# A change to a kernel

A Trainium2 kernel in Tile. Each change is traced through the code before it is run; then its result is given, and at the end why.

## The inputs

From the reference program:

~~~python
D_MODEL = 1024
BATCH = 1
SEQ = 512
DEPTH = 2
N_MIXERS = 2
EPS = 1e-6
LRU_WIDTH = 1280
LRU_BLOCKS = 10
LRU_BLOCK_W = LRU_WIDTH // LRU_BLOCKS
LRU_CONV = 4
LRU_C = 8.0
N_HEADS = 16
HEAD_DIM = 64
N_KV = 4
GROUP = N_HEADS // N_KV
N_BRANCH = 3
CMP_BLOCK = 32
CMP_STRIDE = 16
CMP_HIDDEN = 256
SEL_BLOCK = 64
N_SELECT = 8
WINDOW = 512
Q_BLOCK = 64
FORCED_BONUS = 1e4
NEG = -1e30
Q_COLS = N_HEADS * HEAD_DIM
KV_COLS = 2 * N_KV * HEAD_DIM
NSA_IN = Q_COLS + N_BRANCH * KV_COLS + N_BRANCH * N_HEADS
D_FF = 3072
FFN_CONV = 3
kernel_name = "hybrid_rglru_nsa_convffn"
_drawn_inputs = setup_inputs
def setup_inputs(seed: int = 0) -> dict:
    key = jax.random.key(seed)
    ks = iter(jax.random.split(key, 32))
    n_a = len(range(0, DEPTH, N_MIXERS))
    n_b = len(range(1, DEPTH, N_MIXERS))
    def nrm(shape, scale):
        return jax.random.normal(next(ks), shape, jnp.float32) * scale
    def gain(shape):
        return 1.0 + nrm(shape, 0.05)
    x = nrm((BATCH, SEQ, D_MODEL), 1.0)
    lru_norm_g = gain((n_a, D_MODEL))
    lru_w_in = nrm((n_a, D_MODEL, 2 * LRU_WIDTH), D_MODEL ** -0.5)
    lru_conv_w = nrm((n_a, LRU_CONV, LRU_WIDTH), LRU_CONV ** -0.5)
    lru_conv_b = nrm((n_a, LRU_WIDTH), 0.02)
    lru_gate_w = nrm((n_a, 2, LRU_BLOCKS, LRU_BLOCK_W, LRU_BLOCK_W), LRU_BLOCK_W ** -0.5)
    lru_gate_b = nrm((n_a, 2, LRU_WIDTH), 0.1)
    a_c = jax.random.uniform(next(ks), (n_a, LRU_WIDTH), jnp.float32, 0.9, 0.999)
    s = a_c ** (1.0 / LRU_C)
    lru_a_param = jnp.log(s) - jnp.log1p(-s)
    lru_w_out = nrm((n_a, LRU_WIDTH, D_MODEL), LRU_WIDTH ** -0.5)
    nsa_norm_g = gain((n_b, D_MODEL))
    nsa_w_in = nrm((n_b, D_MODEL, NSA_IN), D_MODEL ** -0.5)
    nsa_cmp_pos = nrm((n_b, 2, CMP_BLOCK, HEAD_DIM), 0.1)
    nsa_cmp_w1 = nrm((n_b, 2, CMP_BLOCK * HEAD_DIM, CMP_HIDDEN), (CMP_BLOCK * HEAD_DIM) ** -0.5)
    nsa_cmp_b1 = nrm((n_b, 2, CMP_HIDDEN), 0.02)
    nsa_cmp_w2 = nrm((n_b, 2, CMP_HIDDEN, HEAD_DIM), CMP_HIDDEN ** -0.5)
    nsa_w_out = nrm((n_b, Q_COLS, D_MODEL), Q_COLS ** -0.5)
    ffn_norm_g = gain((DEPTH, D_MODEL))
    ffn_w_in = nrm((DEPTH, D_MODEL, 2 * D_FF), D_MODEL ** -0.5)
    ffn_conv_w = nrm((DEPTH, FFN_CONV, D_FF), FFN_CONV ** -0.5)
    ffn_conv_b = nrm((DEPTH, D_FF), 0.02)
    ffn_w_out = nrm((DEPTH, D_FF, D_MODEL), D_FF ** -0.5)
    final_norm_g = gain((D_MODEL,))
    return {"x": x, "lru_norm_g": lru_norm_g, "lru_w_in": lru_w_in, "lru_conv_w": lru_conv_w,
            "lru_conv_b": lru_conv_b, "lru_gate_w": lru_gate_w, "lru_gate_b": lru_gate_b,
            "lru_a_param": lru_a_param, "lru_w_out": lru_w_out, "nsa_norm_g": nsa_norm_g,
            "nsa_w_in": nsa_w_in, "nsa_cmp_pos": nsa_cmp_pos, "nsa_cmp_w1": nsa_cmp_w1,
            "nsa_cmp_b1": nsa_cmp_b1, "nsa_cmp_w2": nsa_cmp_w2, "nsa_w_out": nsa_w_out,
            "ffn_norm_g": ffn_norm_g, "ffn_w_in": ffn_w_in, "ffn_conv_w": ffn_conv_w,
            "ffn_conv_b": ffn_conv_b, "ffn_w_out": ffn_w_out, "final_norm_g": final_norm_g}
def setup_inputs(seed=0):
    import zlib
    import numpy as np
    out = dict(_drawn_inputs(seed))
    spreads = {}
    factors = {'lru_gate_b': 3.014, 'nsa_norm_g': 2.73, 'nsa_cmp_b1': 8.0, 'ffn_conv_b': 3.863}
    for name, (base, spread) in spreads.items():
        noise = np.random.default_rng([zlib.crc32(name.encode()), seed]).standard_normal(out[name].shape)
        drawn = base * np.exp(spread * noise) if base else spread * noise
        out[name] = __import__('jax').numpy.asarray(drawn.astype(out[name].dtype))
    for name, factor in factors.items():
        out[name] = (out[name] * factor).astype(out[name].dtype)
    return out
~~~

## The kernel

This version passes the check below. Parts that the changes do not touch are left out, as marked.

~~~python
from contextlib import ExitStack
import numpy as np
import concourse.bass as bass
import concourse.bacc as bacc
import concourse.tile as tile
from concourse import mybir
from concourse.bass_utils import run_bass_kernel_spmd
F32 = mybir.dt.float32
F32R = mybir.dt.float32r
AF = mybir.ActivationFunctionType
ALU = mybir.AluOpType
AX = mybir.AxisListType
NEG = -1e30
NT = 512
KD = 8
NB = 10
NF = 24
DMA = 3
NP = 10
ORD = (3, 0, 2, 1)
BASE = 10
HP = 100
KA, DEF = 8, 5
FILL = ((-.1, .2), (.2, .5), (.66, .8), (.8, 1.), (1., 1.18), (1.18, 1.36), (1.36, 1.54), (1.68, 1.8),
        (1.8, 2.), (2., 2.25), (2.66, 2.8)) + ((2.3, 2.45), (2.45, 2.6)) + tuple(
            (2.8 + .19 * m, 2.99 + .19 * m) for m in range(6))
SLOPE = [2.0 ** (-0.5 * (h + 1)) for h in range(16)]
P_LRUG, P_NSAG, P_FFNG, P_FING = 0, 8, 16, 32
P_CW, P_CB, P_GB, P_AP = 40, 80, 90, 110
P_FW, P_FB = 120, 264
P_B1, P_POS = 312, 316
P_END = 380
C_ID, C_D, C_DC, C_SC, C_ROW, C_ONE, C_SL = 0, 128, 640, 768, 776, 777, 778
C_END = 794
def constants():
    c = np.zeros((128, C_END), np.float32)
    p = np.arange(128)[:, None]
    c[:, C_ID:C_ID + 128] = np.eye(128)
    d = np.arange(512)[None] - 384 - p
    c[:, C_D:C_D + 512] = np.where(d <= 0, d, NEG)
    for i in range(4):
        t = 128 * i + p
        j = np.arange(32)[None]
        dd = np.where((16 * j + 31 <= t) & (j < 31), 16 * j + 15.5 - t, NEG)
        c[:, C_DC + 32 * i:C_DC + 32 * i + 32] = dd
# ... lines 46 to 48 left out
    c[:, C_ROW] = np.arange(128) >= 31
    c[:, C_ONE] = 1.0
    c[:, C_SL:C_SL + 16] = SLOPE
    return c
class Trunk:
    def __init__(self, ctx, tc, a, stages):
        self.ctx, self.tc, self.a, self.stages = ctx, tc, a, stages
        self.nc = tc.nc
        nc = self.nc
        self.T, self.V, self.S, self.G = nc.tensor, nc.vector, nc.scalar, nc.gpsimd
        ep = lambda **k: ctx.enter_context(tc.tile_pool(**k))
        self.cp = ep(name="cp", bufs=1)
        self.wp = ep(name="wp", bufs=2)
        self.np_ = ep(name="np", bufs=2)
    def plan(self):
        a, w = self.a, []
        nsa = (0, 0)
        if "lru" in self.stages:
            gw = lambda n: (a["lru_gate"][n], 256, True)
            for n in range(NB):
                w.append((a["lru_in"][n], 1024, True))
                w.append((a["lru_in"][NB + n], 1024, True))
                if n > 0:
                    w.append(gw(n - 1))
            oa = [(a["lru_oa"][m], 128 * KA, True) for m in range(KD)]
            ob = [(a["lru_ob"][m], 128 * (NB - KA), True) for m in range(KD)]
            w += [gw(NB - 1)] + oa[:DEF] + ob[:DEF]
            for m in range(DEF, KD):
                w += [oa[m], ob[m]]
        for l in range(2):
            if l == 1 and "nsa" in self.stages:
                n0 = len(w)
                w += self.nsa_plan()
                nsa = (n0, len(w) + DMA)
            if f"ffn{l}" in self.stages:
                for f in range(NF):
                    w.append((a["ffn_in"][l, f], 1024, True))
                    w.append((a["ffn_in"][l, NF + f], 1024, True))
                for m in range(KD):
                    for c in range(3):
                        w.append((a["ffn_out"][l, m, c], 1024, True))
        self.ws, self.wi, self.wd, self.wsp = w, 0, 0, 0
        self.wraw, self.wt = {}, {}
        self.wx_in = lambda i: not nsa[0] <= i < nsa[1]
        self.spl = 2
    def wtile(self, i, dt, name):
        if i % 3 == 2 and self.wx_in(i):
            return self.wx.tile([128, 1024], dt, name=name + "x")
        return self.wp.tile([128, 1024], dt, name=name)
    def _dma(self, i):
        src, n, sp = self.ws[i]
        raw = self.wtile(i, F32, "wraw")
        self.nc.sync.dma_start(raw[:, :n], src)
        self.wraw[i] = raw
    def _split(self, i):
        src, n, sp = self.ws[i]
        raw = self.wraw.pop(i)
        hi = self.wtile(i, F32R, "whi")
        lo = self.wtile(i, F32R, "wlo")
        self.S.activation(hi[:, :n], raw[:, :n], AF.Copy)
        self.V.tensor_sub(lo[:, :n], raw[:, :n], hi[:, :n].bitcast(F32))
        self.wt[i] = (hi, lo)
    def w(self):
        i = self.wi
        self.wi += 1
        while self.wd < min(i + DMA, len(self.ws)):
            self._dma(self.wd)
            self.wd += 1
        while self.wsp < min(i + 1 + self.spl, len(self.ws)):
            with self.tc.high_priority(offset=HP):
                self._split(self.wsp)
            self.wsp += 1
        return self.wt.pop(i)
    def mm3(self, ps, wh, wl, xh, xl, first, last):
        mm = self.T.matmul
        mm(ps, wh, xh, start=first, stop=False)
        mm(ps, wh, xl, start=False, stop=False)
        mm(ps, wl, xh, start=False, stop=last)
    def proj(self, ps, w, xs, ks, nk=KD, M=128, off=0):
        hi, lo = w
        for j, k in enumerate(ks):
            xh, xl = xs[k]
            sl = slice(j * M, (j + 1) * M)
            self.mm3(ps, hi[:, sl], lo[:, sl], xh, xl, k == 0, k == nk - 1)
    def tact(self, out, in_, func, **k):
        ins = self.S.activation(out, in_, func, **k)
        ins = getattr(ins, "ins", ins)
        grp = {AF.Tanh: AF.Sigmoid}.get(func, func)
        if grp == self.tgrp:
            deps = [] if self.manual else self.tins[:1]
        else:
            deps, self.tins, self.tgrp = self.tins, [], grp
        for d in deps:
            self.tc.add_manual_dep(ins, d, mybir.DependencyInfo(
                mybir.DependencyClass.NoSync, mybir.DependencyReason.DATA), reason="table order")
        self.tins.append(ins.name)
    def norm_begin(self, gcol):
        self.gcol = gcol
        self.ssum = self.np_.tile([128, NT], F32, name="ssum", bufs=1)
        self.xs = [None] * KD
    def norm_add(self, k, split=True):
        if split:
            self.norm_split(k)
        self.norm_sq(k)
    def norm_split(self, k):
        x = self.x[k]
        g = self.prm[:, self.gcol + k:self.gcol + k + 1]
        xh = self.cp.tile([128, NT], F32R, name=f"xh{k}")
        xl = self.cp.tile([128, NT], F32R, name=f"xl{k}")
        self.S.activation(xh, x, AF.Copy, scale=g)
        self.V.scalar_tensor_tensor(xl, x, g, xh.bitcast(F32), op0=ALU.mult, op1=ALU.subtract)
        self.xs[k] = (xh, xl)
    def norm_sq(self, k):
        x = self.x[k]
        if k == 0:
            self.S.activation(self.ssum, x, AF.Square)
        else:
            sq = self.np_.tile([128, NT], F32, name="sq")
            self.S.activation(sq, x, AF.Square)
            self.V.tensor_add(self.ssum, self.ssum, sq)
    def norm_finish(self, newps):
        T, V = self.T, self.V
        for k in self.sqpend:
            self.norm_sq(k)
        self.sqpend = []
        ps = newps()
        for t in range(4):
            T.matmul(ps[:, t:t + 1], self.ssum[:, 128 * t:128 * t + 128],
                     self.cst[:, C_ONE:C_ONE + 1], start=True, stop=True)
        v = self.np_.tile([128, 4], F32, name="nv", bufs=1)
        V.tensor_scalar(v, ps[:, :4], 1.0 / 1024.0, 1e-6, op0=ALU.mult, op1=ALU.add)
        self.rtok = self.np_.tile([128, 4], F32, name="rtok", bufs=1)
        self.G.tensor_tensor(self.rtok, v, self.mhalf, op=ALU.pow)
    def norm_spread(self, newps):
        T = self.T
        ps = newps()
        for t in range(4):
            T.matmul(ps[:, 128 * t:128 * t + 128], self.rtok[:, t:t + 1].to_broadcast([128, 128]),
                     self.ident, start=True, stop=True)
        self.rbc = self.np_.tile([128, NT], F32, name="rbc", bufs=1)
        self.S.activation(self.rbc, ps, AF.Copy)
    def start(self):
        nc, a = self.nc, self.a
        self.prm = self.cp.tile([128, P_END], F32, name="prm")
        self.cst = self.cp.tile([128, C_END], F32, name="cst")
        self.x = [self.cp.tile([128, NT], F32, name=f"x{k}") for k in range(KD)]
        self.plan()
        self.tins, self.tgrp, self.manual = [], None, False
        self.mhalf = self.cp.tile([128, 4], F32, name="mhalf")
        self.V.memset(self.mhalf, -0.5)
        warm = self.cp.tile([128, 4], F32, name="warm")
        self.S.activation(warm, self.mhalf, AF.Copy)
        nc.scalar.dma_start(self.prm, a["prm"])
        for k in range(KD):
            nc.sync.dma_start(self.x[k], a["x"][k])
            if k in (0, 3):
                self._dma(self.wd)
                self.wd += 1
        nc.scalar.dma_start(self.cst, a["cst"])
        self.ident = self.cst[:, C_ID:C_ID + 128]
    def run(self):
        wx = ExitStack()
        extra = lambda: wx.enter_context(self.tc.tile_pool(name="wx", bufs=1))
        self.wx = extra()
        self.start()
        st = self.stages
        g0 = {"lru": P_LRUG, "ffn0": P_FFNG, "nsa": P_NSAG, "ffn1": P_FFNG + 8}
        seq = [s for s in ("lru", "ffn0", "nsa", "ffn1") if s in st]
        self.norm_begin(g0[seq[0]])
        self.sqpend = list(range(KD))
        for k in range(KD):
            self.norm_split(k)
            if k in (0, 4):
                self._split(self.wsp)
                self.wsp += 1
        for s, nx in zip(seq, seq[1:] + [None]):
            self.next_g = g0[nx] if nx else P_FING
            self.next_split = nx is not None
            if s == "lru":
                self.lru()
            elif s == "nsa":
                wx.close()
                self.spl = 1
                self.nsa()
                self.wx = extra()
                self.spl = 2
            else:
                self.ffn(int(s[-1]))
        if self.next_split or seq[-1][:3] != "ffn":
            with self.tc.tile_pool(name="fin_ps", bufs=2, space=bass.MemoryType.PSUM) as fp:
                for _ in self.final(slice(0, NT), lambda: fp.tile([128, NT], F32, name="acc")):
                    pass
        wx.close()
    def resid(self, m, ps, last=True):
        self.V.tensor_add(self.x[m], ps, self.x[m])
        if last:
            if m == 0:
                self.norm_begin(self.next_g)
            self.norm_add(m, self.next_split)
    def final(self, ts, newps, sq=None):
        T, V, prm = self.T, self.V, self.prm
        n = (ts.stop - ts.start) // 128
        parts = [self.ssum[:, ts]] + ([sq] if sq is not None else [])
        ps = newps()
        for t in range(n):
            for j, p in enumerate(parts):
                T.matmul(ps[:, t:t + 1], p[:, 128 * t:128 * t + 128], self.cst[:, C_ONE:C_ONE + 1],
                         start=(j == 0), stop=(j == len(parts) - 1))
        v = self.np_.tile([128, 4], F32, name="fv")
        V.tensor_scalar(v[:, :n], ps[:, :n], 1.0 / 1024.0, 1e-6, op0=ALU.mult, op1=ALU.add)
        rt = self.np_.tile([128, 4], F32, name="frt")
        self.G.tensor_tensor(rt[:, :n], v[:, :n], self.mhalf[:, :n], op=ALU.pow)
        yield
        ps = newps()
        for t in range(n):
            T.matmul(ps[:, 128 * t:128 * t + 128], rt[:, t:t + 1].to_broadcast([128, 128]),
                     self.ident, start=True, stop=True)
        for k in range(KD):
            x = self.x[k][:, ts]
            if "raw" not in self.stages:
                V.scalar_tensor_tensor(x, x, prm[:, P_FING + k:P_FING + k + 1], ps[:, :128 * n],
                                       op0=ALU.mult, op1=ALU.mult)
            (self.nc.scalar if k % 2 else self.nc.sync).dma_start(self.a["out"][k][:, ts], x)
    def lru(self):
        S, V, G, T, prm = self.S, self.V, self.G, self.T, self.prm
        with ExitStack() as s:
            hp = s.enter_context(self.tc.tile_pool(name="lru_h", bufs=1))
            p = s.enter_context(self.tc.tile_pool(name="lru_t", bufs=2))
            acc = s.enter_context(self.tc.tile_pool(name="lru_ps", bufs=6, space=bass.MemoryType.PSUM))
            col = lambda c: prm[:, c:c + 1]
            newacc = lambda: acc.tile([128, NT], F32, name="acc")
            py, px, pg = {}, {}, {}
            y, xc, xcs, r, ig, u, sq = {}, {}, {}, {}, {}, {}, {}
            hy = {}
            def project(d, n):
                d[n] = acc.tile([128, NT], F32, name="acc")
                self.proj(d[n], self.w(), self.xs, range(KD))
            def yev(n):
                y[n] = hp.tile([128, NT], F32R, name=f"hh{n}").bitcast(F32)
                V.tensor_mul(y[n], py[n], self.rbc)
            def conv(n):
                xr = p.tile([128, NT], F32, name="xr")
                V.tensor_mul(xr, px[n], self.rbc)
                xc[n] = p.tile([128, NT], F32, name="xc", bufs=3)
                S.activation(xc[n], xr, AF.Identity, scale=col(P_CW + 30 + n), bias=col(P_CB + n))
                for k in (2, 1, 0):
                    d = 3 - k
                    V.scalar_tensor_tensor(xc[n][:, d:], xr[:, :NT - d], col(P_CW + 10 * k + n),
                                           xc[n][:, d:], op0=ALU.mult, op1=ALU.add)
                ch = p.tile([128, NT], F32R, name="ch")
                cl = p.tile([128, NT], F32R, name="cl")
                S.activation(ch, xc[n], AF.Copy)
                V.tensor_sub(cl, xc[n], ch.bitcast(F32))
                xcs[n] = (ch, cl)
            def gate_mm(n):
                hi, lo = self.w()
                pg[n] = []
                for j in range(2):
                    ps = acc.tile([128, NT], F32, name="pg", bufs=2)
                    sl = slice(128 * j, 128 * j + 128)
                    self.mm3(ps, hi[:, sl], lo[:, sl], *xcs[n], True, True)
                    pg[n].append(ps)
            def gate_act(n):
                r[n] = hp.tile([128, NT], F32R, name=f"hl{n}").bitcast(F32)
                ig[n] = p.tile([128, NT], F32, name="ig", bufs=6)
                self.tact(r[n], pg[n][0], AF.Sigmoid, bias=col(P_GB + n))
                self.tact(ig[n], pg[n][1], AF.Sigmoid, bias=col(P_GB + 10 + n))
                u[n] = p.tile([128, NT], F32, name="u", bufs=6)
                self.tact(u[n], r[n], AF.Tanh, scale=self.sp[:, 0, n:n + 1])
                G.tensor_mul(ig[n], ig[n], xc[n])
            def exps(ns):
                for n in ns:
                    self.tact(r[n], r[n], AF.Exp, scale=self.sp[:, 1, n:n + 1])
            def sqrts(ns):
                for n in ns:
                    sq[n] = p.tile([128, NT], F32, name="sqr", bufs=5)
                    self.tact(sq[n], u[n], AF.Sqrt)
            def gelus(ns):
                for n in ns:
                    self.tact(y[n], y[n], AF.Gelu_apprx_tanh)
            def back1(n):
                V.scalar_tensor_tensor(u[n], r[n], 1.0, u[n], op0=ALU.add, op1=ALU.mult)
                S.activation(r[n], u[n], AF.Copy, scale=-1.0, bias=1.0)
                V.tensor_mul(ig[n], ig[n], sq[n])
            def back2(n):
                V.scalar_tensor_tensor(ig[n], r[n], 1.0, ig[n], op0=ALU.add, op1=ALU.mult)
                V.tensor_tensor_scan(u[n], r[n], ig[n], 0.0, op0=ALU.mult, op1=ALU.add)
                G.tensor_mul(u[n], u[n], y[n])
            def back3(n):
                hh = hp.tile([128, NT], F32R, name=f"hh{n}")
                hl = hp.tile([128, NT], F32R, name=f"hl{n}")
                S.activation(hh, u[n], AF.Copy)
                V.tensor_sub(hl, u[n], hh.bitcast(F32))
                hy[n] = (hh, hl)
            groups = [[n, n + 1] for n in range(0, NB, 2)]
            late = []
            def at(d, *fs):
                while len(late) <= d:
                    late.append([])
                late[d] += fs
            def tick():
                if late:
                    for f in late.pop(0):
                        f()
            def burst(ns):
                at(0, lambda: exps(ns))
                at(1, lambda: sqrts(ns))
                at(2, lambda: gelus(ns))
                for j, n in enumerate(ns):
                    at(2 + j, lambda n=n: back1(n))
                    at(3 + j, lambda n=n: back2(n))
                    at(4 + j, lambda n=n: back3(n))
            last = {g[-1]: g for g in groups}
            for n in range(NB):
                project(py, n)
                if n > 0:
                    conv(n - 1)
                if n > 1:
                    gate_act(n - 2)
                    if n - 2 in last:
                        burst(last[n - 2])
                tick()
                project(px, n)
                if n > 0:
                    gate_mm(n - 1)
                if n == 0:
                    self.norm_finish(newacc)
                    self.norm_spread(newacc)
                    self.sp = self.softplus(hp)
                yev(n)
                tick()
            def outp(ps, ks):
                hi, lo = self.w()
                for j, k in enumerate(ks):
                    sl = slice(j * 128, j * 128 + 128)
                    self.mm3(ps, hi[:, sl], lo[:, sl], *hy[k], k == 0, k == NB - 1)
            conv(NB - 1)
            gate_act(NB - 2)
            if NB - 2 in last:
                burst(last[NB - 2])
# ... lines 389 to 396 left out
            for m in range(DEF):
                po[m] = acc.tile([128, NT], F32, name="acc")
# ... lines 399 to 402 left out
            for m in range(DEF, KD):
                po[m] = acc.tile([128, NT], F32, name="acc")
# ... lines 405 to 407 left out
    def softplus(self, hp):
        V, S = self.V, self.S
        t = lambda nm: hp.tile([128, NB], F32, name="sp_" + nm)
        z, nz, mx, ab, ex = t("z"), t("nz"), t("mx"), t("ab"), t("ex")
        V.tensor_scalar(z, self.prm[:, P_AP:P_AP + NB], -1.0, None, op0=ALU.mult)
        V.tensor_scalar(mx, z, 0.0, None, op0=ALU.max)
        V.scalar_tensor_tensor(ab, z, -1.0, z, op0=ALU.mult, op1=ALU.max)
        self.tact(ex, ab, AF.Exp, scale=-1.0)
        d, q, q2, po = t("d"), t("q"), t("q2"), t("po")
        V.tensor_scalar(d, ex, 2.0, None, op0=ALU.add)
        V.reciprocal(d, d)
        V.tensor_mul(q, ex, d)
        V.tensor_mul(q2, q, q)
        V.tensor_scalar(po, q2, 2.0 / 17.0, 2.0 / 15.0, op0=ALU.mult, op1=ALU.add)
        for k in (13, 11, 9, 7, 5, 3, 1):
            V.tensor_mul(po, po, q2)
            V.tensor_scalar(po, po, 2.0 / k, None, op0=ALU.add)
        V.tensor_mul(po, po, q)
        V.tensor_add(po, po, mx)
        sp = hp.tile([128, 2, NB], F32, name="sp")
        V.tensor_scalar(sp[:, 0], po, 4.0, None, op0=ALU.mult)
        V.tensor_scalar(sp[:, 1], po, -8.0, None, op0=ALU.mult)
        return sp
    def ffn(self, l):
        S, V, prm = self.S, self.V, self.prm
        col = lambda c: prm[:, c:c + 1]
        with ExitStack() as s:
            hp = s.enter_context(self.tc.tile_pool(name=f"ffn_h{l}", bufs=1))
            p = s.enter_context(self.tc.tile_pool(name=f"ffn_t{l}", bufs=2))
            acc = s.enter_context(self.tc.tile_pool(name=f"ffn_ps{l}", bufs=8, space=bass.MemoryType.PSUM))
            h = []
            for f in range(NF):
                pa = acc.tile([128, NT], F32, name="acc")
                self.proj(pa, self.w(), self.xs, range(KD))
                newacc = lambda: acc.tile([128, NT], F32, name="acc")
                if f == 0:
                    self.norm_finish(newacc)
                pb = acc.tile([128, NT], F32, name="acc")
                self.proj(pb, self.w(), self.xs, range(KD))
                if f == 0:
                    self.norm_spread(newacc)
                ar = p.tile([128, NT], F32, name="ar")
                V.tensor_mul(ar, pa, self.rbc)
                t = p.tile([128, NT], F32, name="t")
                c = P_FW + 72 * l + f
# ... lines 453 to 458 left out
                b = p.tile([128, NT], F32, name="b")
                V.tensor_mul(b, pb, self.rbc)
                V.tensor_mul(b, b, t)
                hh = hp.tile([128, NT], F32R, name=f"fh{f}")
                hl = hp.tile([128, NT], F32R, name=f"fl{f}")
                S.activation(hh, b, AF.Copy)
                V.tensor_sub(hl, b, hh.bitcast(F32))
                h.append((hh, hl))
            for m in range(KD if self.next_split else KD - 1):
                ps = newacc()
                for c in range(3):
                    self.proj(ps, self.w(), h, range(8 * c, 8 * c + 8), nk=NF)
                self.resid(m, ps)
            if not self.next_split:
                m = KD - 1
                ws = [self.w() for c in range(3)]
                fin = iter(())
                for hf in range(2):
                    ts = slice(256 * hf, 256 * hf + 256)
                    hs = [(a[:, ts], b[:, ts]) for a, b in h]
                    ps = newacc()
                    for c in range(3):
                        self.proj(ps[:, :256], ws[c], hs, range(8 * c, 8 * c + 8), nk=NF)
                        next(fin, None)
                    V.tensor_add(self.x[m][:, ts], ps[:, :256], self.x[m][:, ts])
                    sq = self.np_.tile([128, NT], F32, name="sq")
                    S.activation(sq[:, :256], self.x[m][:, ts], AF.Square)
                    fin = self.final(ts, newacc, sq[:, :256])
                for _ in fin:
                    pass
    def nsa_plan(self):
        a = self.a
        i = lambda m: (a["nsa_in"][m], 1024, True)
        w = [i(m) for m in (8, 9, 10, 11)]
        w += [(a["nsa_v"][c], 1024, True) for c in range(4)]
        w += [(a["nsa_g"], 384, True)]
        w += [i(m) for m in (12, 14, 0, 1)]
        w += [i(m) for m in (2, 3, 13, 15, 4, 5, 6, 7)]
        w += [(a["nsa_out"][h, m], 512, True) for h in range(2) for m in range(KD)]
        return w
    def nsa(self):
        S, V, G, T, prm, cst = self.S, self.V, self.G, self.T, self.prm, self.cst
        tc, a = self.tc, self.a
        with ExitStack() as s:
            kp = s.enter_context(tc.tile_pool(name="nsa_k", bufs=1))
            qp = s.enter_context(tc.tile_pool(name="nsa_q", bufs=4))
            K2h = [kp.tile([128, 2, NT], F32R, name=f"K2h{g}") for g in range(4)]
            K2l = [kp.tile([128, 2, NT], F32R, name=f"K2l{g}") for g in range(4)]
            V2 = kp.tile([128, 4, 2, 4, 128], F32R, name="V2")
            Kch = kp.tile([128, 4, 32], F32R, name="Kch")
            Kcl = kp.tile([128, 4, 32], F32R, name="Kcl")
            Vc = kp.tile([128, 4, 128], F32R, name="Vc")
            gtok = kp.tile([128, 4, 48], F32, name="gtok")
            Q = {}
            def project():
                ps = newacc()
                self.proj(ps, self.w(), self.xs, range(KD))
                return ps
            def q_parts(m, ps):
                st = {}
                def qn():
                    st["qn"] = qp.tile([128, NT], F32, name="qn", bufs=1)
                    V.scalar_tensor_tensor(st["qn"], ps(), cst[:, C_SC + m:C_SC + m + 1], self.rbc,
                                           op0=ALU.mult, op1=ALU.mult)
                def ahi():
                    qa = Q[2 * m] = qp.tile([128, NT], F32R, name="qa")
                    S.activation(qa[:64], st["qn"][:64], AF.Copy)
                def bhi():
                    qb = Q[2 * m + 1] = qp.tile([128, NT], F32R, name="qb")
                    S.activation(qb[64:], st["qn"][64:], AF.Copy)
                def alo():
                    qa = Q[2 * m]
                    V.tensor_sub(qa[64:], st["qn"][:64], qa[:64].bitcast(F32))
                def blo():
                    qb = Q[2 * m + 1]
                    V.tensor_sub(qb[:64], st["qn"][64:], qb[64:].bitcast(F32))
                return [(0, "V", qn), (1, "S", ahi), (2, "S", bhi), (2, "V", alo), (3, "V", blo)]
            def k_parts(br, j, ps):
                st = {}
                def kn():
                    st["kn"] = qp.tile([128, NT], F32, name="qn", bufs=1)
                    V.tensor_mul(st["kn"], ps(), self.rbc)
                def hi(gg, o):
                    S.activation(K2h[2 * j + gg][64 * o:64 * o + 64, br], st["kn"][64 * gg:64 * gg + 64], AF.Copy)
                def lo(gg, o):
                    g = 2 * j + gg
                    V.tensor_sub(K2l[g][64 * o:64 * o + 64, br], st["kn"][64 * gg:64 * gg + 64],
                                 K2h[g][64 * gg:64 * gg + 64, br].bitcast(F32))
                r = [(0, "V", kn)]
                for n, (gg, o) in enumerate(((0, 0), (1, 1), (0, 1), (1, 0))):
                    r.append((1 + n, "S", lambda gg=gg, o=o: hi(gg, o)))
                    r.append((2 + n, "V", lambda gg=gg, o=o: lo(gg, o)))
                return r
            def q_tile(m):
                ps = project()
                for d, e, f in q_parts(m, lambda: ps):
                    f()
            def k_tile(br, j):
                ps = project()
                for d, e, f in k_parts(br, j, lambda: ps):
                    f()
            cs = s.enter_context(ExitStack())
            cp = cs.enter_context(tc.tile_pool(name="nsa_c", bufs=1))
            accp = cs.enter_context(tc.tile_pool(name="nsa_acc", bufs=4, space=bass.MemoryType.PSUM))
            newacc = lambda: accp.tile([128, NT], F32, name="acc")
            vps = cs.enter_context(tc.tile_pool(name="nsa_vps", bufs=1, space=bass.MemoryType.PSUM))
            Gt = [cp.tile([128, 16, 4, 31], F32, name=f"G{kv}") for kv in range(2)]
            for kv in range(2):
                for j in range(2):
                    ps = project()
                    if kv == 0 and j == 0:
                        self.norm_finish(newacc)
                        self.norm_spread(newacc)
                    t0 = cp.tile([128, NT], F32, name="t0", bufs=2)
                    V.tensor_mul(t0, ps, self.rbc)
                    tv = t0.rearrange("p (c l) -> p l c", l=16)
                    for gg in range(2):
                        b = 64 * gg
                        for par in range(2):
                            ob = 64 * par
                            for hf in range(2):
                                src = tv[b:b + 64, par::2, hf:hf + 31]
                                pc = P_POS + 32 * kv + 16 * par + 8 * hf
                                pos = prm[b:b + 64, pc:pc + 8].unsqueeze(2).to_broadcast([64, 8, 31])
                                eng = V if hf == 0 else G
                                eng.tensor_add(Gt[kv][ob:ob + 64, 8 * hf:8 * hf + 8, 2 * j + gg, :],
                                               src, pos)
            pv = [vps.tile([128, NT], F32, name=f"v{t}") for t in range(4)]
            for c in range(4):
                hi, lo = self.w()
                for kk in range(2):
                    k = 2 * c + kk
                    xh, xl = self.xs[k]
                    sl = slice(512 * kk, 512 * kk + 512)
                    for t in range(4):
                        ts = slice(128 * t, 128 * t + 128)
                        T.matmul(pv[t], xh[:, ts], hi[:, sl], start=(k == 0), stop=False)
                        T.matmul(pv[t], xh[:, ts], lo[:, sl], start=False, stop=False)
                        T.matmul(pv[t], xl[:, ts], hi[:, sl], start=False, stop=(k == 7))
            for t in range(4):
                rt = self.rtok[:, t:t + 1]
                pvv = pv[t].rearrange("p (b g d) -> p b g d", b=2, g=4)
                hi = V2[:, t, :, :, 0:64]
                S.activation(hi, pvv, AF.Copy, scale=rt)
                V.scalar_tensor_tensor(V2[:, t, :, :, 64:128], pvv, rt, hi.bitcast(F32),
                                       op0=ALU.mult, op1=ALU.subtract)
            hi, lo = self.w()
            pg = newacc()
            for k in range(KD):
                xh, xl = self.xs[k]
                sl = slice(48 * k, 48 * k + 48)
                self.mm3(pg[:48], hi[:, sl], lo[:, sl], xh, xl, k == 0, k == 7)
            gT = qp.tile([128, NT], F32, name="qn", bufs=1)
            V.tensor_mul(gT[:48], pg[:48], self.rbc[:48])
            self.tact(gT[:48], gT[:48], AF.Sigmoid)
            pt = newacc()
            for t in range(4):
                T.transpose(pt[:, 48 * t:48 * t + 48], gT[:48, 128 * t:128 * t + 128], self.ident[:48, :48])
            V.tensor_copy(gtok, pt[:, :192].rearrange("p (t c) -> p t c", t=4))
            V.tensor_scalar(gtok[:, 0, 0:16], gtok[:, 0, 0:16], cst[:, C_ROW:C_ROW + 1], None, op0=ALU.mult)
            for br in range(2):
                k_tile(br, 0)
            hid = []
            w1 = []
            for kv in range(2):
                pm = [newacc() for _ in range(2)]
                for c in range(4):
                    raw = cp.tile([128, 1024], F32, name="w1", bufs=3)
                    self.nc.sync.dma_start(raw, a["cmp_w1"][kv, c])
                    for jj in range(4):
                        j = 4 * c + jj
                        for m in range(2):
                            T.matmul(pm[m][:, :124], raw[:, 256 * jj + 128 * m:256 * jj + 128 * m + 128],
                                     Gt[kv][:, j].rearrange("p g c -> p (g c)"),
                                     start=(j == 0), stop=(j == 15))
                hd = cp.tile([128, 2, 4, 32], F32, name=f"hid{kv}")
                V.memset(hd[:, :, :, 31:32], 0.0)
                for m in range(2):
                    self.tact(hd[:, m, :, :31], pm[m][:, :124].rearrange("p (g c) -> p g c", g=4),
                              AF.Gelu_apprx_tanh, bias=prm[:, P_B1 + 2 * kv + m:P_B1 + 2 * kv + m + 1])
                hid.append(hd)
            w2 = cp.tile([128, 512], F32, name="w2")
            self.nc.sync.dma_start(w2, a["cmp_w2"])
            pk = newacc()
            for m in range(2):
                T.matmul(pk[:, :128], w2[:, 128 * m:128 * m + 128],
                         hid[0][:, m].rearrange("p g c -> p (g c)"), start=(m == 0), stop=(m == 1))
            Kcf = Kch.rearrange("p g c -> p (g c)")
            S.activation(Kcf, pk[:, :128], AF.Copy)
            V.tensor_sub(Kcl.rearrange("p g c -> p (g c)"), pk[:, :128], Kcf.bitcast(F32))
            hv4 = cp.tile([128, 2, 4, 4, 32], F32, name="hv4")
            for m in range(2):
                V.tensor_copy(hv4[:, m], hid[1][:, m].unsqueeze(2).to_broadcast([128, 4, 4, 32]))
            pk = newacc()
            for g in range(4):
                for m in range(2):
                    T.matmul(pk[:, 64 * g:64 * g + 64], hv4[:, m, g].rearrange("p r c -> p (r c)"),
                             w2[:, 256 + 128 * m:256 + 128 * m + 64], start=(m == 0), stop=(m == 1))
            pkv = pk[:, :256].rearrange("p (g d) -> p g d", g=4)
            S.activation(Vc[:, :, :64], pkv, AF.Copy)
            V.tensor_sub(Vc[:, :, 64:], pkv, Vc[:, :, :64].bitcast(F32))
            q_tile(0)
            q_tile(1)
            cs.close()
            ap_ = s.enter_context(tc.tile_pool(name="nsa_a", bufs=2))
            ps_ = s.enter_context(tc.tile_pool(name="nsa_ps", bufs=1, space=bass.MemoryType.PSUM))
            newT = lambda: ps_.tile([128, NT], F32, name="pT", bufs=3)
            newS = lambda: ps_.tile([128, NT], F32, name="pS", bufs=2)
            newP = lambda dt: ap_.tile([128, NT], dt, name="P", bufs=NP)
            oT = {}
            Vz = ap_.tile([128, 4, 128], F32R, name="Vz", bufs=1)
            G.memset(Vz.bitcast(F32), 0.0)
            todo = {}
            def at(step, eng, f):
                todo.setdefault(step, {}).setdefault(eng, []).append(f)
            Pc, Ps, Po = {}, {}, {}
            afill = lambda: ps_.tile([128, NT], F32, name="fill", bufs=1)
            def compressed(g, s0, d):
# ... lines 677 to 679 left out
                def qk(i):
                    if i == 0:
                        st["pc"] = afill()
                    for r in range(4):
                        lq = Q[4 * g + r][:, 128 * i:128 * i + 128]
                        co = st["pc"][:, 128 * i + 32 * r:128 * i + 32 * r + 32]
                        T.matmul(co, lq, Kch[:, g], start=True, stop=False)
                        T.matmul(co, lq, Kcl[:, g], start=False, stop=True)
                def add():
                    st["X"] = ap_.tile([128, NT], F32, name="X", bufs=1)
                    dt = cst[:, C_DC:C_DC + 128].rearrange("p (i c) -> p i c", c=32)
                    V.tensor_add(v4(st["X"]), v4(st["pc"]), dt.unsqueeze(2).to_broadcast([128, 4, 4, 32]))
                def mx():
                    st["mx"] = ap_.tile([128, 16], F32, name="mx", bufs=1)
                    V.reduce_max(st["mx"], v3(st["X"]), axis=AX.X)
                def sub():
                    V.tensor_sub(v3(st["X"]), v3(st["X"]), st["mx"].unsqueeze(2).to_broadcast([128, 16, 32]))
                def slope():
                    sl = cst[:, C_SL + 4 * g:C_SL + 4 * g + 4].unsqueeze(2).to_broadcast([128, 4, 32])
                    for i in range(4):
                        G.tensor_mul(v4(st["X"])[:, i], v4(st["X"])[:, i], sl)
                def norm():
                    sm = st["sm"] = ap_.tile([128, 4, 4], F32, name="smc", bufs=1)
                    V.reduce_sum(sm.rearrange("p i r -> p (i r)"), v3(st["X"]), axis=AX.X)
                    V.reciprocal(sm, sm)
                    V.tensor_mul(sm, sm, gtok[:, :, 4 * g:4 * g + 4])
                def scale():
                    sm = st["sm"].rearrange("p i r -> p (i r)").unsqueeze(2)
                    G.tensor_mul(v3(st["X"]), v3(st["X"]), sm.to_broadcast([128, 16, 32]))
                def tr():
                    st["pt"] = newT()
                    for i in range(4):
                        ts = slice(128 * i, 128 * i + 128)
                        T.transpose(st["pt"][:, ts], st["X"][:, ts], self.ident)
                def hi():
                    ph = ap_.tile([128, NT], F32R, name="ch", bufs=1)
                    S.activation(ph, st["pt"], AF.Copy)
                    Pc[g] = [ph]
                def lo():
                    pl = ap_.tile([128, NT], F32R, name="cl", bufs=1)
                    V.tensor_sub(pl, st["pt"], Pc[g][0].bitcast(F32))
                    Pc[g].append(pl)
                    for r in range(4):
                        q = slice(32 * r, 32 * r + 32)
                        V.tensor_copy(Vz[q, r], Vc[q, g].bitcast(F32))
# ... lines 725 to 737 left out
            def scores(u, steps):
# ... lines 739 to 744 left out
                def qk(b):
                    st["sp", b] = newS()
                    for r in range(b * per, b * per + per):
                        lq = Q[4 * g + r][:, qs]
                        so = st["sp", b][:, n * (r % per):n * (r % per) + n]
                        T.matmul(so, lq, K2h[g][:, br, :n], start=True, stop=False)
                        T.matmul(so, lq, K2l[g][:, br, :n], start=False, stop=True)
                def red(b):
                    if b == 0:
                        st["sm"] = ap_.tile([128, 4], F32, name="sm", bufs=3)
                        st["nm"] = ap_.tile([128, 4], F32, name="nm")
                        st["c"] = ap_.tile([128, 4], F32, name="c", bufs=3)
                    pt = newP(F32)
                    for r in range(b * per, b * per + per):
                        o = n * (r % per)
                        Ps[u].append(pt[:, o:o + n])
                        V.tensor_tensor_reduce(pt[:, o:o + n], st["sp", b][:, o:o + n],
                                               cst[:, C_D + 384 - 128 * i:C_D + 512], -SLOPE[4 * g + r],
                                               3e38, ALU.add, ALU.min, accum_out=st["nm"][:, r:r + 1])
                def ex(b):
                    for r in range(b * per, b * per + per):
                        pp = Ps[u][r]
                        self.tact(pp, pp, AF.Exp, scale=-1.0, bias=st["nm"][:, r:r + 1],
                                  accum_out=st["sm"][:, r:r + 1])
                def cc(r0, r1):
                    c = st["c"][:, r0:r1]
                    gc = 16 * (br + 1) + 4 * g
                    V.reciprocal(c, st["sm"][:, r0:r1])
                    V.tensor_mul(c, c, gtok[:, i, gc + r0:gc + r1])
                def sc(r):
                    G.tensor_scalar(Ps[u][r], Ps[u][r], st["c"][:, r:r + 1], 1.0, op0=ALU.mult, op1=ALU.mult)
# ... lines 776 to 789 left out
            def values(u, steps):
# ... lines 791 to 793 left out
                def tr(kt):
                    st["t", kt] = newT()
                    for r in range(4):
                        T.transpose(st["t", kt][:, 128 * r:128 * r + 128],
                                    Ps[u][r][:, 128 * kt:128 * kt + 128], self.ident)
                def hi(kt):
                    st["h", kt] = ap_.tile([128, NT], F32R, name="ph", bufs=3)
                    S.activation(st["h", kt], st["t", kt], AF.Copy)
                def lo(kt):
                    st["l", kt] = self.np_.tile([128, NT], F32R, name="sq")
                    V.tensor_sub(st["l", kt], st["t", kt], st["h", kt].bitcast(F32))
                def pv(kt):
                    if br == 0 and kt == 0:
                        Po[g, i] = ps_.tile([128, NT], F32, name="pO", bufs=2)
                    po = Po[g, i]
                    last = br == 1 and kt == i
                    T.matmul(po, V2[:, kt, br, g], st["h", kt], start=(br == 0 and kt == 0), stop=False)
                    if last:
                        for r in range(4):
                            for pc in Pc[g]:
                                T.matmul(po[:, 128 * r:128 * r + 128], Vz[:, r], pc[:, qs],
                                         start=False, stop=False)
                    T.matmul(po, V2[:, kt, br, g], st["l", kt], start=False, stop=last)
# ... lines 817 to 825 left out
                def tmp():
                    st["tmp"] = self.np_.tile([128, 4, 128], F32, name="ssum", bufs=1)
                    S.activation(st["tmp"][:64], pov()[64:], AF.Copy)
                def add():
                    st["o"] = ap_.tile([128, 2, 128], F32, name="Ou", bufs=1)
                    for e in range(2):
                        V.tensor_add(st["o"][64 * e:64 * e + 64], pov()[:64, e::2], st["tmp"][:64, e::2])
                def ohi():
                    if g not in oT:
                        pl_, hn, ln = (ap_, f"oh{g}", f"ol{g}") if g < 2 else (kp, f"K2h{g - 2}", f"K2l{g - 2}")
                        oT[g] = (pl_.tile([128, 2, NT], F32R, name=hn, bufs=1),
                                 pl_.tile([128, 2, NT], F32R, name=ln, bufs=1))
                    S.activation(oT[g][0][:, :, qs], st["o"], AF.Copy)
                def olo():
                    oh, ol = oT[g]
                    V.tensor_sub(ol[:, :, qs], st["o"], oh[:, :, qs].bitcast(F32))
# ... lines 842 to 845 left out
            def proj_in(kind, x):
                def run(steps):
                    st = {}
                    def ch(k):
                        if k == 0:
                            st["ps"], st["w"] = afill(), self.w()
                        hi, lo = st["w"]
                        sl = slice(128 * k, 128 * k + 128)
                        self.mm3(st["ps"], hi[:, sl], lo[:, sl], *self.xs[k], k == 0, k == KD - 1)
                    for k in range(KD):
                        at(steps[k], "T", lambda k=k: ch(k))
                    s1 = steps[-1] + 1
                    if kind == "q":
                        parts = q_parts(x, lambda: st["ps"])
                    else:
                        parts = k_parts(*x, lambda: st["ps"])
                    for d, e, f in parts:
                        at(s1 + d, e, f)
                return KD, run
            def proj_out(hf, m, newps):
                def run(steps):
                    st = {}
                    def ch(j):
                        if j == 0:
                            st["ps"], st["w"] = newps(), self.w()
                        hi, lo = st["w"]
                        sl = slice(128 * j, 128 * j + 128)
                        oh, ol = oT[2 * hf + j // 2]
                        self.mm3(st["ps"], hi[:, sl], lo[:, sl], oh[:, j % 2], ol[:, j % 2], j == 0, j == 3)
                    for j in range(4):
                        at(steps[j], "T", lambda j=j: ch(j))
                    at(steps[-1] + 1, "V", lambda: self.resid(m, st["ps"], last=(hf == 1)))
# ... lines 878 to 938 left out
def body(tc, a, stages=("lru", "ffn0", "nsa", "ffn1")):
    with ExitStack() as ctx:
        Trunk(ctx, tc, a, stages).run()
# ... lines 942 to 948 left out
    prm = [col(f["lru_norm_g"][0]), col(f["nsa_norm_g"][0]), col(f["ffn_norm_g"][0]),
           col(f["ffn_norm_g"][1]), col(f["final_norm_g"])]
# ... lines 951 to 985 left out
def kernel(**inputs):
    nc = bacc.Bacc("TRN2", target_bir_lowering=False, num_devices=1)
    arrays, a = {}, {}
    for name, v in pack(inputs).items():
        arrays[f"in_{name}_dram"] = v
        a[name] = nc.dram_tensor(f"in_{name}_dram", v.shape, mybir.dt.from_np(v.dtype),
                                 kind="ExternalInput").ap()
    a["out"] = nc.dram_tensor("out_0_dram", (8, 128, 512), F32, kind="ExternalOutput").ap()
# ... lines 994 to 999 left out
~~~

## The check

Each version is built for the chip and then run in the instruction-level simulator with its race detector on. The run must end, and the outputs must be finite and agree with the reference within bounds. A version can fail by a data race, a semaphore race, a deadlock, NaN or inf, wrong values, a read of memory that it has not written, or a refusal by the build. The simulator fills memory that was never written with NaN and refuses most reads of bytes that still belong to an earlier tile. Tile gives a tile its slot at its first write; tiles of one tag take their slots in the order in which the code first writes them, while other ready work may be reordered; a deadlock over slots is found when the kernel is built.

## Change 1, to the kernel above

~~~diff
--- before.py
+++ after.py
@@ -16,6 +16,8 @@
 NB = 10
 NF = 24
 DMA = 3
+WARM = 10
+KG = 4
 NP = 10
 ORD = (3, 0, 2, 1)
 BASE = 10
@@ -68,8 +70,10 @@
             for n in range(NB):
                 w.append((a["lru_in"][n], 1024, True))
                 w.append((a["lru_in"][NB + n], 1024, True))
-                if n > 0:
+                if n > 1:
                     w.append(gw(n - 1))
+                if n == 1:
+                    w.append(gw(0))
             oa = [(a["lru_oa"][m], 128 * KA, True) for m in range(KD)]
             ob = [(a["lru_ob"][m], 128 * (NB - KA), True) for m in range(KD)]
             w += [gw(NB - 1)] + oa[:DEF] + ob[:DEF]
@@ -98,15 +102,17 @@
     def _dma(self, i):
         src, n, sp = self.ws[i]
         raw = self.wtile(i, F32, "wraw")
-        self.nc.sync.dma_start(raw[:, :n], src)
         self.wraw[i] = raw
+        if i > 0:
+            self.nc.sync.dma_start(raw[:, :n], src)
     def _split(self, i):
         src, n, sp = self.ws[i]
         raw = self.wraw.pop(i)
         hi = self.wtile(i, F32R, "whi")
         lo = self.wtile(i, F32R, "wlo")
-        self.S.activation(hi[:, :n], raw[:, :n], AF.Copy)
-        self.V.tensor_sub(lo[:, :n], raw[:, :n], hi[:, :n].bitcast(F32))
+        for c in ([slice(0, n // 2), slice(n // 2, n)] if i == 0 else [slice(0, n)]):
+            self.S.activation(hi[:, c], raw[:, c], AF.Copy)
+            self.V.tensor_sub(lo[:, c], raw[:, c], hi[:, c].bitcast(F32))
         self.wt[i] = (hi, lo)
     def w(self):
         i = self.wi
@@ -149,7 +155,7 @@
     def norm_add(self, k, split=True):
         if split:
             self.norm_split(k)
-        self.norm_sq(k)
+        self.norm_sq(k, k == 0)
     def norm_split(self, k):
         x = self.x[k]
         g = self.prm[:, self.gcol + k:self.gcol + k + 1]
@@ -158,9 +164,9 @@
         self.S.activation(xh, x, AF.Copy, scale=g)
         self.V.scalar_tensor_tensor(xl, x, g, xh.bitcast(F32), op0=ALU.mult, op1=ALU.subtract)
         self.xs[k] = (xh, xl)
-    def norm_sq(self, k):
+    def norm_sq(self, k, first):
         x = self.x[k]
-        if k == 0:
+        if first:
             self.S.activation(self.ssum, x, AF.Square)
         else:
             sq = self.np_.tile([128, NT], F32, name="sq")
@@ -168,13 +174,13 @@
             self.V.tensor_add(self.ssum, self.ssum, sq)
     def norm_finish(self, newps):
         T, V = self.T, self.V
-        for k in self.sqpend:
-            self.norm_sq(k)
-        self.sqpend = []
         ps = newps()
+        parts = [self.ssum] + ([self.ssum2] if self.ssum2 is not None else [])
+        self.ssum2 = None
         for t in range(4):
-            T.matmul(ps[:, t:t + 1], self.ssum[:, 128 * t:128 * t + 128],
-                     self.cst[:, C_ONE:C_ONE + 1], start=True, stop=True)
+            for j, s in enumerate(parts):
+                T.matmul(ps[:, t:t + 1], s[:, 128 * t:128 * t + 128], self.cst[:, C_ONE:C_ONE + 1],
+                         start=(j == 0), stop=(j == len(parts) - 1))
         v = self.np_.tile([128, 4], F32, name="nv", bufs=1)
         V.tensor_scalar(v, ps[:, :4], 1.0 / 1024.0, 1e-6, op0=ALU.mult, op1=ALU.add)
         self.rtok = self.np_.tile([128, 4], F32, name="rtok", bufs=1)
@@ -198,26 +204,48 @@
         self.V.memset(self.mhalf, -0.5)
         warm = self.cp.tile([128, 4], F32, name="warm")
         self.S.activation(warm, self.mhalf, AF.Copy)
-        nc.scalar.dma_start(self.prm, a["prm"])
+        self._dma(0)
+        src, n, _ = self.ws[0]
+        h0, h1 = slice(0, n // 2), slice(n // 2, n)
+        nc.scalar.dma_start(self.prm[:, :P_CW], a["prm"][:, :P_CW])
+        nc.sync.dma_start(self.wraw[0][:, h0], src[:, h0])
         for k in range(KD):
             nc.sync.dma_start(self.x[k], a["x"][k])
-            if k in (0, 3):
-                self._dma(self.wd)
-                self.wd += 1
+            if k == 1:
+                nc.sync.dma_start(self.wraw[0][:, h1], src[:, h1])
+            if k == 4:
+                self._dma(1)
+                self.wd = 2
         nc.scalar.dma_start(self.cst, a["cst"])
+        nc.scalar.dma_start(self.prm[:, P_CW:], a["prm"][:, P_CW:])
         self.ident = self.cst[:, C_ID:C_ID + 128]
+    def warm_up(self, n):
+        z = self.np_.tile([128, NT], F32R, name="ssum", bufs=1)
+        self.V.memset(z.bitcast(F32), 0.0)
+        with self.tc.tile_pool(name="warm_ps", bufs=1, space=bass.MemoryType.PSUM) as p:
+            ps = p.tile([128, NT], F32, name="warm")
+            for _ in range(n):
+                self.T.matmul(ps, z[:, :128], z, start=True, stop=True)
     def run(self):
         wx = ExitStack()
         extra = lambda: wx.enter_context(self.tc.tile_pool(name="wx", bufs=1))
         self.wx = extra()
+        self.warm_up(WARM)
         self.start()
         st = self.stages
         g0 = {"lru": P_LRUG, "ffn0": P_FFNG, "nsa": P_NSAG, "ffn1": P_FFNG + 8}
         seq = [s for s in ("lru", "ffn0", "nsa", "ffn1") if s in st]
         self.norm_begin(g0[seq[0]])
-        self.sqpend = list(range(KD))
+        self.ssum2 = self.np_.tile([128, NT], F32, name="rbc", bufs=1)
         for k in range(KD):
             self.norm_split(k)
+            if k < KG:
+                sq = self.ssum2 if k == 0 else self.np_.tile([128, NT], F32, name="sq")
+                self.G.tensor_mul(sq, self.x[k], self.x[k])
+                if k > 0:
+                    self.G.tensor_add(self.ssum2, self.ssum2, sq)
+            else:
+                self.norm_sq(k, k == KG)
             if k in (0, 4):
                 self._split(self.wsp)
                 self.wsp += 1
@@ -360,7 +388,8 @@
                     at(4 + j, lambda n=n: back3(n))
             last = {g[-1]: g for g in groups}
             for n in range(NB):
-                project(py, n)
+                if n != 1:
+                    project(py, n)
                 if n > 0:
                     conv(n - 1)
                 if n > 1:
@@ -373,6 +402,7 @@
                     gate_mm(n - 1)
                 if n == 0:
                     self.norm_finish(newacc)
+                    project(py, 1)
                     self.norm_spread(newacc)
                     self.sp = self.softplus(hp)
                 yev(n)
~~~

### Trace

1. The hunks, in order.
- Constants: `WARM = 10`, `KG = 4`.
- `plan`: the position of `gw(0)` is written as `if n == 1`, and the others as `if n > 1`.
- `_dma`: weight 0 gets a tile but no transfer. `_split`: weight 0 is cut into two column halves.
- `norm_add`, `norm_sq`: the caller now says which square comes first.
- `norm_finish`: the pending squares are gone, and up to two partial sums go into the PSUM columns.
- `start`: `prm` is loaded in two parts, and weight 0 in two halves.
- `warm_up`: tag "ssum" in `np_` plus one bank in `warm_ps`.
- `run`: `ssum2` under tag "rbc", with squares on GpSimd for k<4 and on ScalarE/VectorE from 4.
- `lru`: `project(py, 1)` moves between `norm_finish` and `norm_spread`.

2. Does the weight list still match the calls? The list starts in[0], in[10] for n=0. For n=1 it adds in[1], in[11], and then gw(0) through `if n == 1`. For n=2 it adds in[2], in[12], gw(1). Calls: `project(py,0)` takes 0, `project(px,0)` takes 1, the moved `project(py,1)` takes 2 = in[1], `project(px,1)` takes 3 = in[11], and `gate_mm(0)` takes 4 = gw(0). At n=2, py takes 5, px takes 6 and `gate_mm(1)` takes 7 = gw(1). At n=9 the last gate in the loop is gw(8), and gw(9) follows. The list order is in fact unchanged, and so is the consumption order.

3. Is every raw weight loaded once and before its split? `_dma(0)` stores `self.wraw[0]` without a transfer. `start` then writes `[:, h0]` (0:512) and, at k=1, `[:, h1]` (512:1024). Together they cover n=1024. At k=4 `_dma(1)` loads weight 1 and `self.wd = 2`. In `run`, `_split(0)` comes at k=0 and `_split(1)` at k=4, both after all of `start`. `w()` with i=0 then issues `_dma(2)` and `_split(2)`. Weight 0 is never requested again, because `wd` is 2. The two halves of split 0 write hi and lo over 0:512 and 512:1024, so `proj` reads no unwritten column.

4. Weight slots around the moved projection. In `wp` (2 slots) tiles go 0,1,3,4; in `wx` (1 slot) they go 2,5. `w()` with i=1 splits weight 3, whose `whi` slot is freed by the py0 matmuls, already emitted. `w()` with i=2, now inside n=0, splits weight 4, whose slot is freed by the px0 matmuls, also emitted and independent of `rbc`. `w()` with i=3 splits weight 5 into the `wx` slot, freed by the py1 matmuls from i=2. Raw tile 4 reuses the slot of raw 1, read by `_split(1)`. No cycle appears.

5. PSUM slots in `lru_ps`: 6 for "acc", 2 for "pg", eight banks. The new order is py0, px0, finish, py1, spread, px1; then py2, the seventh, takes a slot that one of these has released. `yev(0)` reads py0 at the end of n=0 and needs only `rbc`. Could the spread wait on something behind py2? Its matmuls read `rtok`, made from the finish bank by VectorE and GpSimd, and it sits in slot 4, free from the start. px0 is released by `conv(0)` at n=1. py1 is read by `yev(1)`, while its dictionary entry was set at n=0. The guard `if n != 1` prevents a second allocation. Closed.

6. `warm_up` runs before `start`. Are `T`, `V`, `np_` set? `__init__` sets them. `self.V.memset(z.bitcast(F32), 0.0)` writes all 512 columns before `T.matmul(ps, z[:, :128], z, ...)`. K=128, M=128 and N=512 fill exactly one 2 KiB bank. Is a zero fill through a bitcast acceptable for an F32R operand? `G.memset(Vz.bitcast(F32), 0.0)` feeds F32R matmuls in the same way, and zero has no bits to round. Ten writes to one bank come from one engine and one array tile, and the Trainium skill's PSUM page says matmul writes land in issue order. Nobody reads the result. The pool closes before `lru_ps` opens, and its reuse is tracked by Tile.

7. Tag "ssum" has one slot: z first, then the ssum of `norm_begin`. Its first write is `S.activation(self.ssum, x, AF.Square)` at k=4, which must wait for the last warm matmul. Those matmuls depend only on the memset. The sizes agree at 2048 bytes per partition, so `np_` does not grow.

8. Tag "rbc" has one slot: ssum2 first, then the real `rbc`. GpSimd writes ssum2 whole at k=0 with `tensor_mul`, adds for k=1,2,3, and `norm_finish` reads it in four matmuls. `norm_spread` writes `rbc` after those matmuls, and its own input depends on them. Does the moved py1 read ssum2? It reads only `xs` and weights. Closed by the reader in `for j, s in enumerate(parts)`.

9. Squares: k=0..3 go to ssum2. k=4 starts ssum through `self.norm_sq(k, k == KG)`, and k=5,6,7 add to it. All eight squares are counted once. The "sq" tag has two slots, with tiles k=1,2,3,5,6,7. Tile 3 waits for the add of 1, and tile 5 (ScalarE) waits for the GpSimd add of 2, neither behind later work. Operands are fp32 in SBUF, legal on GpSimd. The GpSimd chain through ssum2 keeps each partition in its own core, and Tile orders it as well.

10. Accumulation in `norm_finish`: for each t, j=0 has start=True and j=1 has start=False, stop=True, into one column. By the Trainium skill's PSUM page a start clears the bits of the bank, not the data. The pair for t=0 is finished before t=1 clears, so column 0 keeps its sum. At j=1 the bit was just set by j=0, so it adds. In later stages `self.ssum2 = None` gives one part with start and stop both true. The attribute exists before the first call because `run` sets it.

11. Does any printed reader still use `sqpend`, or the old one-argument `norm_sq`? `norm_add` passes `k == 0` as `first`, and `resid` goes through `norm_add` after `norm_begin` at m=0. No printed line names `sqpend` any more. Lines 878 to 938 are left out and cannot be checked.

12. `prm` halves: 0:40 first, 40:380 later on the same queue after `cst`. `norm_split` uses columns 0..7, in the first part. Softplus at 110..119 and the conv columns at 40 and up come from the second part, emitted before them in `start`. Completion of the first DMA says nothing of the second, but each reader depends on its own writer through Tile's tracking. `x[0..7]` are all still loaded before use.

13. Activation tables: the moved matmuls add no `tact` call. Copy and Square were already issued outside it, and the order of Exp, Sigmoid and Tanh is the same.

14. Weighing: the riskiest new access is the tenancy of ssum2 in the single "rbc" slot while py1 is inserted before the spread. It closes because `norm_finish` contains the last read of ssum2 and py1 needs neither tile. Weight order, slots, coverage and accumulation flags all came out consistent. The forecast is that the version passes, with the remaining doubt in unseen lines and builder checks.

Verdict before the run: it passes the check (chance of passing: 91 in 100).

### Result

The version passed the check.

## Why change 1 passed

A near version deadlocked:

~~~text
DeadlockException: Deadlock detected!
Tile ssum_170 (needed by I-171, InstMemset from kernel.py::224) is waiting for a slot of tag 'ssum' (without tag= or offset=, a tile's tag is its name) of pool 'np' (bufs=1); all of that tag's slots are held by ssum_97.
Tile wraw_377 (needed by I-378, InstDMACopy from kernel.py::107) is waiting for a slot of tag 'wraw' (without tag= or offset=, a tile's tag is its name) of pool 'wp' (bufs=2); all of that tag's slots are held by wraw_215, wraw_259.
[cut]
~~~

From that version to this one:

~~~diff
--- before.py
+++ after.py
@@ -220,14 +220,16 @@
         nc.scalar.dma_start(self.prm[:, P_CW:], a["prm"][:, P_CW:])
         self.ident = self.cst[:, C_ID:C_ID + 128]
-    def warm_up(self, newps, n):
+    def warm_up(self, n):
         z = self.np_.tile([128, NT], F32R, name="ssum", bufs=1)
         self.V.memset(z.bitcast(F32), 0.0)
-        ps = newps()
-        for _ in range(n):
-            self.T.matmul(ps, z[:, :128], z, start=True, stop=True)
+        with self.tc.tile_pool(name="warm_ps", bufs=1, space=bass.MemoryType.PSUM) as p:
+            ps = p.tile([128, NT], F32, name="warm")
+            for _ in range(n):
+                self.T.matmul(ps, z[:, :128], z, start=True, stop=True)
     def run(self):
         wx = ExitStack()
         extra = lambda: wx.enter_context(self.tc.tile_pool(name="wx", bufs=1))
         self.wx = extra()
+        self.warm_up(WARM)
         self.start()
         st = self.stages
@@ -304,5 +306,4 @@
             col = lambda c: prm[:, c:c + 1]
             newacc = lambda: acc.tile([128, NT], F32, name="acc")
-            self.warm_up(newacc, WARM)
             py, px, pg = {}, {}, {}
             y, xc, xcs, r, ig, u, sq = {}, {}, {}, {}, {}, {}, {}
~~~

The fragile spot is the one slot of tag "ssum" in `np_`. The warm-up tile `z` and the norm's `self.ssum` share it, so whichever comes second waits for the last reader of the first.

In the near version `self.warm_up(newacc, WARM)` stood in `lru`, after `run` had filled `self.ssum`. The sum is still needed by the matmuls of `norm_finish`, written later. The message says so: `ssum_170`, needed by the `InstMemset`, waits for the slot held by `ssum_97`. The rest of the cycle is likely this: the warm-up's `newps()` tile was the first "acc" tile and its matmuls needed `z`. The "acc" tiles of `norm_finish` could not be first written before it, so the reads that would free `ssum_97` never came. The wait of `wraw_377` is likely a consequence, with the projections stalled too.

Here `self.warm_up(WARM)` precedes `self.start()` and `norm_begin`. `z` takes the empty slot, its readers need only `self.V.memset(z.bitcast(F32), 0.0)`, and the first write of `self.ssum` at k=4 simply follows them. The bank comes from `warm_ps`, closed before `lru_ps` opens. The deciding rule, slots given at first write and in code order within a tag, is the check's; the held slot comes from the message.

On a chip. No chip run of this version is shown, and a pass in the simulator leaves that open.

The trace in hindsight. Step 7 decided it: `z` holds "ssum" first and its matmuls "depend only on the memset", which is what the near version lacked. Step 6 supplies the call order and the separate bank. Step 14 ranked the "rbc" tenancy of `ssum2` as riskiest, while the run points to "ssum"; both were closed. The recount agrees: weights 0 to 7 match their calls, and "sq" serves k=1, 2, 3, 5, 6, 7. Step 11 named lines 878 to 938 as unseen; the pass settles that doubt and the builder doubt of step 14 for this build.

To carry over. When a warm-up or scratch tile borrows a one-slot tag, check whether the current holder still has a reader written later in the code, and whether that reader must wait behind work that needs the new tile.
